# A change to a kernel

A Trainium2 kernel in Tile for eight cores. Each change is traced through the code before it is run; then its result is given, and at the end why.

## The inputs

From the reference program:

~~~python
D_MODEL = 1024
BATCH = 1
SEQ = 512
DEPTH = 1
CTX_LEN = 256
GRID_W = 64
NORM_EPS = 1e-6
A_GROUPS = 8
A_WIDTH = 1024
A_GW = A_WIDTH // A_GROUPS
A_CHUNK = 128
B_HEADS = 8
B_HEAD_DIM = 128
B_WIDTH = B_HEADS * B_HEAD_DIM
B_CHUNK = 64
SHORT_CONV = 3
D_FF = 2816
FFN_CONV = 3
OFF_K = 0
OFF_V = OFF_K + B_WIDTH
OFF_BA = OFF_V + B_WIDTH
OFF_Q = OFF_BA + 4 * B_HEADS
OFF_Z = OFF_Q + B_WIDTH
OFF_U = OFF_Z + B_WIDTH
OFF_AV = OFF_U + A_WIDTH
OFF_GA = OFF_AV + A_WIDTH
OFF_GB = OFF_GA + D_MODEL
IN_COLS = OFF_GB + D_MODEL
STATE_COLS = OFF_Q
kernel_name = 'hybrid_gmlp_gdn_dit_block'
_first_inputs = setup_float32
_narrow_inputs = setup_float32
~~~

The reference program's inputs, by name, type and shape, before any split over the cores:

~~~text
x: bfloat16 [1, 512, 1024]
c: bfloat16 [1, 1024]
ctx: bfloat16 [1, 256, 1024]
c_ctx: bfloat16 [1024]
w_mod: bfloat16 [1, 1024, 6144]
b_mod: bfloat16 [1, 6144]
norm1_g: bfloat16 [1, 1024]
w_in: bfloat16 [1, 1024, 8224]
conv_qkv: bfloat16 [1, 3, 3072]
a_log: bfloat16 [1, 2, 8]
dt_bias: bfloat16 [1, 2, 8]
onorm_g: bfloat16 [1, 128]
w_proj_b: bfloat16 [1, 1024, 1024]
a_ln_g: bfloat16 [1, 1024]
a_ln_b: bfloat16 [1, 1024]
a_ws: bfloat16 [1, 8, 128, 128]
a_bs: bfloat16 [1, 8, 128]
w_proj_a: bfloat16 [1, 1024, 1024]
w_out: bfloat16 [1, 1024, 1024]
norm2_g: bfloat16 [1, 1024]
w_up: bfloat16 [1, 1024, 5632]
ffn_conv_w: bfloat16 [1, 3, 2816]
ffn_conv_b: bfloat16 [1, 2816]
w_down: bfloat16 [1, 2816, 1024]
final_g: bfloat16 [1024]
~~~

## The kernel

This version passes the check below. Parts that the changes do not touch are left out, as marked.

~~~python
import numpy as np
import ml_dtypes
from concourse import mybir
import concourse.bass as bass
BF = mybir.dt.bfloat16
F32 = mybir.dt.float32
I32 = mybir.dt.int32
I16 = mybir.dt.int16
ALU = mybir.AluOpType
AF = mybir.ActivationFunctionType
G8 = [list(range(8))]
EPS = 1e-6
D = 1024
NB = 1056 + 1024
OFF_K, OFF_V, OFF_BA, OFF_Q = 0, 1024, 2048, 2080
OFF_Z, OFF_U, OFF_AV, OFF_GA = 3104, 4128, 5152, 6176
A8 = ("core_a", "core_b", "hbm")
LEVELS = [1, 2, 4, 8, 16, 32, 64]
def input_shard_spec():
    return {
        "x": (None, A8, None),
        "ctx": (None, A8, None),
# ... lines 23 to 32 left out
def _const_table():
# ... lines 34 to 38 left out
    def add(name, m):
        nonlocal pos
        cols[name] = (pos, pos + m.shape[1])
        pos += m.shape[1]
        mats.append(m.astype(np.float32))
    add("id", p == f)
    add("ones", np.ones((128, 128)))
    add("tf", p <= f)
# ... lines 47 to 58 left out
def kernel(tc, ins, outs):
    nc = tc.nc
    V, S, T, P = nc.vector, nc.scalar, nc.tensor, nc.gpsimd
# ... lines 62 to 69 left out
    def bank(name, shape, dt=F32, tag="b"):
        return ps.tile(shape, dt, name=name, tag=tag, bufs={"b": 5, "f": 2, "a": 1}[tag])
    cur = [eb]
    def tile(name, shape, dt=BF, pool=None, tag=None):
        return (pool or cur[0]).tile(shape, dt, name=name, **({"tag": tag, "bufs": 1} if tag else {}))
# ... lines 75 to 77 left out
    def C(name):
        a, b = ccol[name]
        return cst[:, a:b]
# ... lines 81 to 88 left out
    def rows(eng, t, r0, ap, n=128):
        k = ap.shape[-1] // n
        eng.dma_start(out=t[r0 : r0 + k, 0:n], in_=ap.rearrange("o (k p) -> (o k) p", p=n))
# ... lines 92 to 99 left out
    rows(nc.scalar, prn, 0, ins["norm1_g"])
    S.activation(one1[:], one1[:], AF.Tanh)
    rows(P, prn, 8, b_mod[:, bass.ds(pid * 256, 256)])
    alog = tile("alog", [128, 2])
    dtb = tile("dtb", [128, 2])
    P.dma_start(out=alog[:], in_=ins["a_log"].rearrange("o d h -> o (d h)").broadcast_to([128, 2]))
    P.dma_start(out=dtb[:], in_=ins["dt_bias"].rearrange("o d h -> o (d h)").broadcast_to([128, 2]))
    cvp = tile("cvp", [3, 3, 128])
    P.dma_start(out=cvp[:], in_=ins["conv_qkv"][0].rearrange("t (w c) -> t w c", w=3)[:, :, bass.ds(pid * 128, 128)])
    nc.scalar.dma_start(out=cst[:, 256:], in_=ctab[:, 256:])
    def wslice(name, off, n=128):
        t = tile(name, [128, 8, n], tag=name)
        d = nc.sync.dma_start(out=t[:], in_=w_in[:, bass.ds(pid * n + off, n)].rearrange("(k p) f -> p k f", p=128))
        return t, d
# ... lines 114 to 130 left out
    def ld(eng, out_, in_):
        later.append(eng.dma_start(out=out_, in_=in_))
# ... lines 133 to 137 left out
    lnb = tile("lnb", [128, 128])
    ld(nc.sync, lnb[:], ins["a_ln_b"].broadcast_to([128, 128]))
    ong = tile("ong", [128, 128])
    ld(nc.sync, ong[:], ins["onorm_g"].broadcast_to([128, 128]))
    wm2 = tile("wm2", [128, 8, 512])
    ld(nc.sync, wm2[:], w_mod[:, bass.ds(pid * 512 + 2048, 512)].rearrange("(k p) f -> p k f", p=128))
# ... lines 144 to 146 left out
    ld(nc.sync, ffp[3:4, 0:352], ins["ffn_conv_b"][:, :])
    r8 = lambda ap: ap.rearrange("o (k p) -> (o k) p", p=128)
    ld(nc.sync, prb[0:8, :], r8(ins["norm2_g"]))
    ld(nc.sync, prb[8:16, :], r8(ins["final_g"].rearrange("(o d) -> o d", o=1)))
    ld(nc.sync, prb[16:20, :], r8(b_mod[:, bass.ds(pid * 512 + 2048, 512)]))
    def big(name, src, k, n, pool=None):
        t = tile(name, [128, k, n], pool=pool)
        for h in range(0, k, 2):
            later.append(nc.sync.dma_start(out=t[:, h : h + 2, :], in_=src[h * 128 : (h + 2) * 128, :].rearrange("(k p) f -> p k f", p=128)))
        return t
# ... lines 157 to 162 left out
    m2g = tile("m2g", [128, 8, 4], F32, pool=sb)
    lsg = tile("lsg", [128, 8, 8], F32, pool=sb)
    gag = [tile(f"gag{j}", [128, 8, 64], pool=sb) for j in range(2)]
    usg = tile("usg", [128, 8, 64], pool=sb)
    og = tile("og", [128, 8, 64], pool=sb)
    allout = [xg, cg, m1g, m2g, lsg, *gag, usg, og]
    ccx = [None, None]
    def open_cc(stack, tiles):
        ccx[0] = stack.enter_context(tc.collective(replica_groups=G8, shared_outs=[t[:] for t in tiles], sems=len(tiles)))
        ccx[1] = iter(ccx[0].sems)
# ... lines 173 to 175 left out
        def __init__(self, ins):
            self.ins = ins
    def gather(dst, src, pat="R p f -> S p R f", rearr=False):
        cc = ccx[0]
        sem = next(ccx[1])
        n0 = len(nc.cur_bb.bb.instructions)
        inc = cc.remote_dma_broadcast_einops(dst, src, remote_sem=sem, **{"rearrange" if rearr else "repeat": pat})
        trig = [i_ for i_ in nc.cur_bb.bb.instructions[n0:] if isinstance(i_, mybir.InstRemoteDMABroadcastHostgenTriggerAnt)][-1]
        cc.wait_inc(sem, inc, acquire=[dst])
        return Trigger(trig)
    def order(i_, j_, cls=mybir.DependencyClass.NoSync):
        tc.add_manual_dep(i_.ins, j_.ins.name, mybir.DependencyInfo(cls, mybir.DependencyReason.DATA), reason="order")
        return i_
    def nosync(i_, j_):
        return order(i_, j_)
    def sync(i_, j_):
        return order(i_, j_, mybir.DependencyClass.Sync)
    def warm(n, after):
        p = bank("warm", [128, 512], F32, "f")
        for _ in range(n):
            after = nosync(T.matmul(p[:], C("id"), cst[:, 0:512], start=True, stop=True), after)
        return after
    def rsqrt(x, shape, name):
        y = tile(name + "_y", shape, F32)
        t = tile(name + "_t", shape, F32)
        V.tensor_scalar(t[:].bitcast(I32), x.bitcast(I32), 1, None, ALU.logical_shift_right)
        V.tensor_scalar(y[:].bitcast(I32), t[:].bitcast(I32), -1, 0x5F3759DF, ALU.mult, ALU.add)
        for _ in range(2):
            V.scalar_tensor_tensor(t[:], x, -0.5, y[:], ALU.mult, ALU.mult)
            V.tensor_tensor(t[:], t[:], y[:], ALU.mult)
            V.scalar_tensor_tensor(y[:], t[:], 1.5, y[:], ALU.add, ALU.mult)
        return y
# ... lines 208 to 212 left out
    def power(x, shape, name, e, op0=None, s0=0.0):
        y = tile(name, shape, F32)
        if op0 is not None:
            P.tensor_scalar(y[:], x, s0, None, op0)
            x = y[:]
        return y, P.tensor_tensor(y[:], x, pws[e][0 : shape[0], 0:1].broadcast_to(shape), ALU.pow)
    sqj = tile("sqj", [96, D], tag="sqj")
    ssa = tile("ssa", [96, 2], F32)
# ... lines 221 to 223 left out
    yz = [(l, d) for l in range(6) for d in range(2)]
    zero = lambda l, d: P.memset(Yt[d][l][:].rearrange("p a b -> p (a b)").bitcast(I32), 0)
    for l, d in yz[:4]:
        zero_i = zero(l, d)
# ... lines 228 to 231 left out
    th = tile("cth", [128, 16], F32)
    nosync(S.activation(th[:], pT[:, 0:16], AF.Tanh, scale=0.5), sq_i)
    V.scalar_tensor_tensor(th[:], th[:], 1.0, pT[:, 0:16], ALU.add, ALU.mult)
    cT = tile("cT", [128, 8, 2], pool=sb)
    cT_i = V.tensor_scalar(cT[:].rearrange("p k v -> p v k"), th[:].rearrange("p (v k) -> p v k", v=2), 0.5, None, ALU.mult)
    ssx = tile("ssx", [96, 1], F32)
    ssx_i = nosync(V.tensor_scalar(ssx[:], ssa[:, 0:1], ssa[:, 1:2], 1.0 / D, ALU.add, ALU.mult), cT_i)
    rsx, rsx_i = power(ssx[:], [96, 1], "rsx", -0.5)
    nosync(rsx_i, zero_i)
    xn = tile("xn", [96, D], tag="xn")
    xn_i = V.tensor_scalar(xn[:, 0:512], xin[:, 0:512], rsx[:], None, ALU.mult)
    xn2_i = S.activation(xn[:, 512:1024], xin[:, 512:1024], AF.Copy, scale=rsx[:])
    m1p = bank("m1p", [128, 2, 2])
    for j in range(2):
        for k in range(8):
            m1_i = T.matmul(m1p[:, j, :], wm1[:, k, j * 128 : (j + 1) * 128], cT[:, k, :], start=k == 0, stop=k == 7)
    pnp = bank("pnp", [128, 10], BF)
    nosync(T.transpose(pnp[:], prn[:, :], cst[0:10, 0:10]), m1_i)
    pN = tile("pN", [128, 10], F32)
    nosync(V.tensor_copy(pN[:], pnp[:]), xn_i)
    n1T, b1T = pN[:, 0:8], pN[:, 8:10]
    m1s = tile("m1s", [128, 2, 2], F32)
    V.tensor_tensor(m1s[:], m1p[:], b1T.unsqueeze(2).broadcast_to([128, 2, 2]), ALU.add)
    fl = lambda t: t[:].rearrange("p a b -> p (a b)")
    fl3 = lambda t: t[:].rearrange("p r a b -> p r (a b)")
    gather(m1g[:], fl(m1s))
    cxp = bank("cxp", [128, 8, 32], BF)
# ... lines 259 to 265 left out
    A1 = tile("A1", [128, 8, 2], F32)
    V.scalar_tensor_tensor(A1[:], m1v[:, 8:16, :], 1.0, n1T.unsqueeze(2).broadcast_to([128, 8, 2]), ALU.add, ALU.mult)
    xts = tile("xts", [128, 8, 64])
    cts = tile("cts", [128, 8, 32])
    ctf = tile("ctf", [128, 8, 32], F32)
    bc = lambda ap, n: ap.broadcast_to([128, 8, n])
    V.tensor_tensor(ctf[:], cxp[:], bc(A1[:, :, 1:2], 32), ALU.mult)
    V.tensor_tensor(cts[:], ctf[:], bc(m1v[:, 0:8, 1:2], 32), ALU.add)
    gather(fl3(cg), fl(cts))
    gate = None
    for k in range(8):
        if k % 2:
            ins_ = V.tensor_scalar(xts[:, k, :], xtp[k % 2][:, k // 2, :], A1[:, k, 0:1], m1v[:, k, 0:1], ALU.mult, ALU.add)
        else:
            ins_ = S.activation(xts[:, k, :], xtp[k % 2][:, k // 2, :], AF.Identity, scale=A1[:, k, 0:1], bias=m1v[:, k, 0:1])
        pgate = ins_
    gather(fl3(xg), fl(xts))
    def pg(i_):
        tc.add_manual_dep(i_.ins, pgate.ins.name, mybir.DependencyInfo(mybir.DependencyClass.Sync, mybir.DependencyReason.DATA), reason="keep the queue free")
        return i_
    def tok_mm(outf, h, nt, w, after=None):
        for t in range(nt):
            for k in range(8):
                i_ = T.matmul(outf(t), h[:, k, 128 * t : 128 * t + 128], w[:, k, :], start=k == 0, stop=k == 7)
                if after is not None:
                    order(i_, after)
        return i_
    pe = [None]
    def pe_order(i_):
        if pe[0] is not None:
            order(i_, pe[0])
        pe[0] = i_
        return i_
    def mm(o, l, r, start, stop):
        return pe_order(T.matmul(o, l, r, start=start, stop=stop))
    def tr(o, i_):
        return pe_order(T.transpose(o, i_, C("id")))
    fills = []
    def fill(n):
        for _ in range(min(n, len(fills))):
            fills.pop(0)()
    hx = tile("hx", [128, 8, 512])
    hc = tile("hc", [128, 8, 256])
# ... lines 309 to 313 left out
    wbs = tile("wbs", [128, 8, 4])
    wbs_i = pg(P.tensor_copy(wbs[:].unsqueeze(3), wba[:].rearrange("p k (c h) -> p k c h", h=8)[:, :, :, bass.ds(pid, 1)]))
    nosync(wbs_i, hc_i)
    for l, d in yz[4:]:
        nosync(zero(l, d), wbs_i)
    for k in range(8):
        hx_i = V.tensor_copy(hx[:, k, :].rearrange("p (r f) -> p r f", r=8), xg[:, :, k, :])
# ... lines 321 to 323 left out
    def proj_c(w, h, n, tag):
        st = {}
        def go(k):
            if k == 0:
                st["p"] = bank("pj", [128, n], F32, tag)
            mm(st["p"][:].rearrange("p (r f) -> p r f", r=8), w[:, k, :], h[:, :, k, :], k == 0, k == 7)
            if k == 7:
                st["r"] = eb.tile([128, n], BF, name="cvr", tag=f"cvr{n}", bufs=2)
                st["i"] = S.activation(st["r"][:], st["p"][:], AF.Copy)
        return st, [lambda k=k: go(k) for k in range(8)]
    def conv_c(st, wi, n, dst, tag, after=None):
        s2 = {}
        def go(k):
            r = st["r"]
            if k == 0:
                s2["y"] = bank("cv", [128, n], F32, tag)
            y = s2["y"]
            if k == 0:
                mm(y[:], dg[:, 3 * wi + 1, :], r[:], True, False)
            elif k == 1:
                mm(y[:, 1:n], dg[:, 3 * wi, :], r[:, 0 : n - 1], False, False)
            else:
                mm(y[:, 0 : n - 1], dg[:, 3 * wi + 2, :], r[:, 1:n], False, True)
                u = eb.tile([128, n], BF, name="cvu", tag=f"cvu{n}", bufs=2)
                t_ = s2["t"] = S.activation(u[:], y[:], AF.Tanh, scale=0.5)
                if after is not None:
                    nosync(t_, after[0])
                s2["v"] = V.scalar_tensor_tensor(dst, u[:], 1.0, y[:], ALU.add, ALU.mult)
        return s2, [lambda k=k: go(k) for k in range(3)]
    def run(ts):
        for t_ in ts:
            t_()
    def toks(src, n, nm, tag, evac):
        st = {}
        def go(t):
            if t == 0:
                st["tp"] = bank("tp" + nm, [128, n, 128], BF, tag)
            tr(st["tp"][:, t, :], src[:, t * 128 : (t + 1) * 128])
            if t == n - 1:
                evac(st["tp"])
        return [lambda t=t: go(t) for t in range(n)]
    def proj_tm(w, tag, st):
        def go(t, k):
            if t == 0 and k == 0:
                st["p"] = bank("pt", [128, 4, 128], F32, tag)
            st["i"] = mm(st["p"][:, t, :], hx[:, k, 128 * t : 128 * t + 128], w[:, k, :], k == 0, k == 7)
        return [lambda t=t, k=k: go(t, k) for t in range(4) for k in range(8)]
    def proj_cm(w, j0, tag, done):
        st = {}
        def go(b, k):
            if b == 0 and k == 0:
                st["p"] = bank("pu", [128, 512], F32, tag)
            mm(st["p"][:, 256 * b : 256 * b + 256].rearrange("p (r f) -> p r f", r=4), w[:, k, j0 : j0 + 128], xg[:, 4 * b : 4 * b + 4, k, :], k == 0, k == 7)
            if b == 1 and k == 7:
                done(st["p"])
        return [lambda b=b, k=k: go(b, k) for b in range(2) for k in range(8)]
    kT = tile("kT", [128, 768])
    qT = tile("qT", [128, 512])
    vT = tile("vT", [128, 768])
    st_kc, t_kc = proj_c(wk, cg, 256, "b")
# ... lines 384 to 389 left out
    for i in range(9):
        i_ = V.tensor_scalar(dg[:, i, :], C("id"), cvT[:, i // 3, i % 3 : i % 3 + 1], None, ALU.mult)
        if i > 2:
            order(i_, hx_i)
    run(conv_c(st_kc, 0, 256, kT[:, 0:256], "b")[1])
    xrp = bank("xrp", [128, 8, 64], BF, "b")
    xrp_0 = None
# ... lines 397 to 407 left out
    za = tile("za", [128, 6, 2], F32)
    V.tensor_tensor(za[:], bap[:, :, 2:4], dtb[:].unsqueeze(1).broadcast_to([128, 6, 2]), ALU.add)
    zab = tile("zab", [128, 6, 2], F32)
    zab_i = V.scalar_tensor_tensor(zab[:], za[:], -1.0, za[:], ALU.mult, ALU.min)
    tb = tile("tb", [128, 6, 2], F32)
    tb_i = S.activation(tb[:], bap[:, :, 0:2], AF.Tanh, scale=0.5)
    ze_i = S.activation(zab[:], zab[:], AF.Exp)
    kcv, t_ = conv_c(st_kx, 0, 512, kT[:, 256:768], "b")
    run(t_)
    nosync(kcv["t"], ze_i)
    order(kcv["v"], zab_i)
    eal = tile("eal", [128, 2], F32)
    nosync(S.activation(eal[:], alog[:], AF.Exp), pgate)
    zln = tile("zln", [128, 6, 2], F32)
    ln_i = nosync(S.activation(zln[:], zab[:], AF.Ln, bias=1.0), kcv["t"])
    nosync(ln_i, tb_i)
    lexp_i = nosync(S.activation(one1[:], one1[:], AF.Exp), ln_i)
    sq = tile("rksq", [128, 6, 128], tag="rksq")
    order(V.tensor_tensor(sq[:].rearrange("p t f -> p (t f)"), kT[:], kT[:], ALU.mult), zab_i)
# ... lines 427 to 438 left out
    njs = tile("njs", [128, 2, 6], F32)
    V.tensor_tensor(njs[:], beta[:], rk2[:].unsqueeze(1).broadcast_to([128, 2, 6]), ALU.mult)
    kk = []
    for t0, n in ((0, 4), (4, 2)):
# ... lines 443 to 447 left out
    kkj = tile("kkj", [128, 2, 6, 128], tag="kkj")
    kj = lambda d, a, n: njs[:, d, a : a + n].unsqueeze(2).broadcast_to([128, n, 128])
    ka_i = V.tensor_tensor(kkj[:, 0, 0:4, :], kk[0][:], kj(0, 0, 4), ALU.mult)
    kb_i = V.tensor_tensor(kkj[:, 0, 4:6, :], kk[1][:], kj(0, 4, 2), ALU.mult)
    V.scalar_tensor_tensor(zln[:], za[:], 0.0, zln[:], ALU.max, ALU.add)
    g = tile("g", [128, 2, 6], F32)
    g_i = V.scalar_tensor_tensor(
        g[:].rearrange("p d t -> p t d"), zln[:], -1.0, eal[:].unsqueeze(1).broadcast_to([128, 6, 2]), ALU.mult, ALU.mult
    )
    for i_ in (ka_i, kb_i):
        nosync(i_, g_i)
    st_vc, t_vc = proj_c(wv, cg, 256, "f")
    st_vx, t_vx = proj_c(wv, xg, 512, "f")
    run(t_vc)
    gt = tile("gt", [128, 2, 6, 128], tag="gt")
    E = tile("E", [128, 2, 6, 128])
# ... lines 464 to 474 left out
    gl = tile("gl", [128, 12])
    nosync(P.tensor_copy(gh[:], gf), gtp_i)
    gl_i = P.tensor_tensor(gl[:], gf, gh[:], ALU.subtract)
    qk4 = tile("qk4", [128, 6], F32)
    nosync(P.tensor_scalar(qk4[:], kss[:], 0.25, None, ALU.mult), gl_i)
    irk, _ = power(qk4[:], [128, 6], "irk", 0.5)
    for d in range(2):
# ... lines 482 to 485 left out
        e1 = bank("e1", [128, 4, 128])
        mm(e1[:], C("id"), C("nb" if d else "nf").unsqueeze(1).broadcast_to([128, 4, 128]), True, False)
        mm(e1[:], st, gt[:, d, 2:6, :], False, True)
        e_i = S.activation(E[:, d, 2:6, :], e1[:], AF.Exp)
        if d == 0:
            run(t_av[16:24])
    for t in (4, 5):
        nosync(S.activation(kkj[:, 1, t, :], kk[1][:, t - 4, :], AF.Copy, scale=njs[:, 1, t : t + 1]), e_i)
    for i_ in (ka_i, kb_i):
        nosync(i_, gtv_i)
    order(V.tensor_tensor(kkj[:, 1, 0:4, :], kk[0][:], kj(1, 0, 4), ALU.mult), gtv_i)
    cup = bank("cup", [128, 36])
# ... lines 498 to 501 left out
    ex_i = S.activation(ex[:].rearrange("p a d t -> p (a d t)"), cup[:], AF.Exp)
    nosync(ex_i, e_i)
    MT = tile("MT", [128, 2, 6, 128])
    for d in range(2):
# ... lines 506 to 512 left out
    run(t_av[24:32])
    va = tile("va", [128, 4, 128])
    lst = tile("lst", [128, 2, 4], F32)
    for t in range(4):
        g_i = S.activation(va[:, t, :], av["p"][:, t, :], AF.Gelu_apprx_tanh, accum_out=lst[:, 0, t : t + 1])
        nosync(g_i, ex_i)
    gelu_i = [g_i]
    Ti = [tile(f"Ti{d}", [128, 6, 128]) for d in range(2)]
    Ri = [tile(f"Ri{d}", [128, 6, 128]) for d in range(2)]
    idb = C("id").unsqueeze(1).broadcast_to([128, 6, 128])
    for d in range(2):
        nosync(P.tensor_copy(Ti[d][:], idb), hc_i)
        nosync(P.tensor_copy(Ri[d][:], idb), hc_i)
    def half(ap, hi, s):
        v = ap.rearrange("p m (b h s) -> p m b h s", h=2, s=s)
        return v[:, :, :, 1 if hi else 0, :]
    def wide(ap, s):
        return ap.rearrange("p (b s) -> p b s", s=s).unsqueeze(1).broadcast_to([128, 6, 64 // s, s])
    chains = {}
    def chained(key, i_):
        if key in chains:
            order(i_, chains[key])
        chains[key] = i_
        return i_
    def first_level(d):
        tcol = half(Ti[d][:], d == 1, 1)
        yp = bank("yp", [128, 6, 64, 1])
        for m in range(6):
            mm(yp[:, m], MT[:, d, m, :], tcol[:, m], True, True)
        chained("v", V.copy_predicated(tcol, wide(C(f"{'mb' if d else 'mf'}1").bitcast(I16), 1), yp[:]))
    def first_r(d):
        rcol, msk = half(Ri[d][:], d == 0, 1), C(f"{'mf' if d else 'mb'}1")
        if d:
            return chained("v", V.copy_predicated(rcol, wide(msk.bitcast(I16), 1), half(MT[:, d], d == 0, 1)))
        r1 = tile(f"r1{d}", [128, 6, 64, 1])
        P.tensor_tensor(r1[:], half(MT[:, d], d == 0, 1), wide(msk, 1), ALU.mult)
        return P.tensor_tensor(rcol, rcol, r1[:], ALU.add)
    Ys = {}
    def step_y(d, s):
        Y = Yt[d][LEVELS.index(s) - 1]
        tcol = half(Ti[d][:], d == 1, s)
        yp = bank("yp", [128, 6, 64 // s, s])
        for m in range(6):
            mm(yp[:, m], MT[:, d, m, :], tcol[:, m], True, True)
        chained("v", V.tensor_tensor(half(Y[:], d == 1, s), yp[:], wide(C(f"{'mb' if d else 'mf'}{s}"), s), ALU.mult))
        Ys[d] = Y
    pend = {}
    def pre_z(d, s):
        if s < 64:
            tcol = half(Ti[d][:], d == 1, s)
            zp = pend["z", d] = bank("zp", [128, 6, 64 // s, s])
            if d:
                mm(zp[:], C("id"), tcol, True, False)
    def step_z(d, s):
        if s == 64:
            return
        tcol, yc = half(Ti[d][:], d == 1, s), half(Ys[d][:], d == 1, s)
        zp = pend["z", d]
        for m in range(6):
            mm(zp[:, m], Ri[d][:, m, :], yc[:, m], d == 0, d == 0 or m == 5)
        if d:
            chained("s", S.copy(tcol, zp[:]))
        else:
            chained("v", V.tensor_tensor(tcol, tcol, zp[:], ALU.add))
    def step_w(d, s):
        rcol = half(Ri[d][:], d == 0, s)
        wp = bank("wp", [128, 6, 64 // s, s])
        if d:
            mm(wp[:], C("id"), rcol, True, False)
        for m in range(6):
            mm(wp[:, m], Ys[d][:, m, :], rcol[:, m], d == 0, d == 0 or m == 5)
        if d:
            chained("s", S.copy(rcol, wp[:]))
        else:
            chained("v", V.tensor_tensor(rcol, rcol, wp[:], ALU.add))
    ktok = tile("ktok", [128, 6, 128])
    nkg = tile("nkg", [128, 2, 6, 128])
    kd = tile("kd", [128, 2, 6, 128])
    vs = tile("vs", [128, 6, 128], tag="rksq")
    qtok = tile("qtok", [128, 4, 128])
    qg = tile("qg", [128, 2, 4, 128], tag="wq")
    QK = tile("QK", [128, 2, 4, 128], tag="xn")
    QKj = tile("QKj", [128, 2, 4, 128])
    qss = tile("rqss", [128, 4], F32)
    rq2 = tile("rq2", [128, 4], F32)
    col = lambda ap, n: ap.unsqueeze(2).broadcast_to([128, n, 128])
    def ev_k(tp):
        S.copy(ktok[:], tp[:])
        for d in range(2):
            nosync(P.tensor_tensor(nkg[:, d], ktok[:], col(nex[:, d], 6), ALU.mult), r0_i)
        for d in range(2):
            P.tensor_tensor(kd[:, d], ktok[:], col(jx[:, d], 6), ALU.mult)
    def ev_v(tp):
        for t in range(6):
            S.activation(vs[:, t, :], tp[:, t, :], AF.Copy, scale=irk[:, t : t + 1])
    def ev_q(tp):
        S.copy(qtok[:], tp[:])
        for d in range(2):
            P.tensor_tensor(qg[:, d], qtok[:], col(ex[:, 0, d, 2:6], 4), ALU.mult)
    qn = {}
    def q_norm(t):
        if t == 0:
            sq = tile("rqsq", [128, 4, 128])
            V.tensor_tensor(sq[:].rearrange("p t f -> p (t f)"), qT[:], qT[:], ALU.mult)
            qn["sq"], qn["p"] = sq, bank("rqssp", [128, 4], F32, "f")
        mm(qn["p"][:, t : t + 1], qn["sq"][:, t, :], C("ones")[:, 0:1], True, True)
        if t == 3:
            V.tensor_scalar(qss[:], qn["p"][:], 4 * EPS, None, ALU.add)
            V.tensor_scalar(rq2[:], qss[:], 16384.0 * EPS, None, ALU.mult)
    def qk_mm(t):
        if t == 0:
            qn["k"] = bank("qk", [128, 4, 128], F32, "f")
        mm(qn["k"][:, t, :], kT[:, (t + 2) * 128 : (t + 3) * 128], qT[:, t * 128 : (t + 1) * 128], True, True)
    def qk_done(d, h):
        for t in (2 * h, 2 * h + 1):
            S.activation(QKj[:, d, t, :], qn["k"][:, t, :], AF.Copy, scale=js[:, d, t + 2 : t + 3])
        if h:
            P.tensor_tensor(QK[:, d], QKj[:, d], E[:, d, 2:6, :], ALU.mult)
    st_q, t_q = proj_c(wq, xg, 512, "f")
    lt = {}
    awT = tile("awT", [128, 128])
    pB = tile("pB", [128, 34], F32, pool=sb)
    sc = tile("sc", [128, 128])
    def mix_a():
        p = bank("awp", [128, 128], BF, "f")
        tr(p[:], aw[:])
        S.copy(awT[:], p[:])
    def mix_b():
        p = bank("scp", [128, 128], F32, "f")
        mm(p[:], lnb[:], awT[:], True, False)
        mm(p[:], C("ones")[0:1, :], absr[:], False, True)
        S.copy(sc[:], p[:])
    def late_a():
        p = bank("prbp", [128, 34], BF, "f")
        pe_order(T.transpose(p[:, 0:21], prb[:], cst[0:21, 0:21]))
        for j in range(3):
            pe_order(T.transpose(p[:, 22 + 4 * j : 26 + 4 * j], ffp[:, j * 128 : (j + 1) * 128], cst[0:4, 0:4]))
        S.copy(pB[:, 0:21], p[:, 0:21])
        S.copy(pB[:, 22:34], p[:, 22:34])
    zs_ = {}
    t_z = proj_tm(wz, "a", zs_)
    zz = tile("zz", [128, 4, 128])
    zt = tile("zt", [128, 4, 128])
    def z_done():
        p = zs_["p"]
        S.activation(zt[:], p[:], AF.Tanh, scale=0.5)
        for t in range(4):
            V.scalar_tensor_tensor(zz[:, t], zt[:, t], 1.0, p[:, t], ALU.add, ALU.mult)
        P.tensor_tensor(zz[:], zz[:], ong[:].unsqueeze(1).broadcast_to([128, 4, 128]), ALU.mult)
    def zf(n):
        return [t_z.pop(0) for _ in range(n)]
    fills += t_vx[4:] + t_q
    fills += toks(kT, 6, "k", "f", ev_k)
    fills += conv_c(st_vc, 1, 256, vT[:, 0:256], "f", gelu_i)[1]
    fills += zf(3)
    fills += conv_c(st_vx, 1, 512, vT[:, 256:768], "f", gelu_i)[1]
    fills += zf(2)
    fills += conv_c(st_q, 2, 512, qT[:], "f", gelu_i)[1]
    fills += zf(3)
    fills += toks(vT, 6, "v", "f", ev_v)
    fills += zf(2)
    fills += toks(qT, 4, "q", "f", ev_q)
    fills += zf(2)
    fills += [lambda t=t: q_norm(t) for t in range(4)]
    fills += [late_a] + zf(1) + [mix_a] + zf(1)
    fills += [lambda t=t: qk_mm(t) for t in range(4)] + [mix_b]
    first_level(0)
    r0_i = first_r(0)
    run(t_vx[:4])
    first_level(1)
    fill(2)
    step_y(0, 2)
    first_r(1)
    fill(2)
    step_y(1, 2)
    fill(2)
    for n_, s in enumerate(LEVELS[1:]):
        pre_z(0, s)
        pre_z(1, s)
        step_z(0, s)
        fill(1)
        step_w(0, s)
        fill(2)
        step_z(1, s)
        fill(2)
        if s < 64:
            step_y(0, 2 * s)
        fill(2)
        step_w(1, s)
        fill(1)
        if s < 64:
            step_y(1, 2 * s)
        fill(2)
        if n_ == 0:
            vsq = tile("vsq", [128, 128])
            for t in range(4):
                S.activation(vsq[:], va[:, t, :], AF.Square, accum_out=lst[:, 1, t : t + 1])
            gather(lsg[:], fl(lst))
    uT = tile("uT", [128, 512])
    gs = tile("gs", [128, 2, 512], tag="wk")
    t_u = proj_cm(wu, 0, "f", lambda p: S.activation(uT[:], p[:], AF.Gelu_apprx_tanh))
    def g_done(p, j):
        S.activation(gs[:, j, :], p[:], AF.Tanh, scale=0.5)
        gather(gag[j][:], gs[:, j, :], "R p (S f) -> S p R f", True)
    t_g = [t_ for j in range(2) for t_ in proj_cm(wg, j * 128, "f", lambda p, j=j: g_done(p, j))]
    A2 = tile("A2", [128, 8], F32, pool=sb)
    vln = tile("vln", [128, 4, 128])
    us = tile("us", [128, 4, 128])
    m2v = m2g[:].rearrange("p r j -> p (r j)")
    def late_m(j):
        if j == 0:
            lt["m"] = bank("m2p", [128, 4], F32, "a")
        for k in range(8):
            mm(lt["m"][:, j : j + 1], wm2[:, k, j * 128 : (j + 1) * 128], cT[:, k, 0:1], k == 0, k == 7)
    def late_done():
        m2s = tile("m2s", [128, 4], F32)
        V.tensor_tensor(m2s[:], lt["m"][:], pB[:, 16:20], ALU.add)
        gather(m2g[:], m2s[:])
        V.scalar_tensor_tensor(A2[:], m2v[:, 16:24], 1.0, pB[:, 0:8], ALU.add, ALU.mult)
    def ln_stats():
        lsum = tile("lsum", [128, 8], F32)
        nosync(V.tensor_reduce(lsum[:], lsg[:].rearrange("p r f -> p f r"), axis=mybir.AxisListType.X, op=ALU.add), lt['sv'])
        V.tensor_scalar(lsum[:], lsum[:], 1.0 / D, None, ALU.mult)
        lvar = tile("lvar", [128, 4], F32)
        P.tensor_tensor(lvar[:], lsum[:, 0:4], lsum[:, 0:4], ALU.mult)
        P.tensor_tensor(lvar[:], lsum[:, 4:8], lvar[:], ALU.subtract)
        lrs, _ = power(lvar[:], [128, 4], "lrs", -0.5, ALU.add, EPS)
        lt['s'], lt['r'] = lsum, lrs
    def ln_apply():
        lsum, lrs = lt['s'], lt['r']
        for t in range(4):
            nosync(V.tensor_scalar(vln[:, t, :], va[:, t, :], lsum[:, t : t + 1], lrs[:, t : t + 1], ALU.subtract, ALU.mult), lt['on'])
    def mix_c():
        p = bank("smp", [128, 4, 128], F32, "f")
        for t in range(4):
            mm(p[:, t, :], vln[:, t, :], awT[:], True, True)
        V.scalar_tensor_tensor(us[:], p[:], pB[:, 20:21], sc[:].unsqueeze(1).broadcast_to([128, 4, 128]), ALU.mult, ALU.add)
        V.tensor_tensor(us[:].rearrange("p t f -> p (t f)"), us[:].rearrange("p t f -> p (t f)"), uT[:], ALU.mult)
        gather(usg[:], us[:].rearrange("p t f -> p (t f)"), "R p (S f) -> S p R f", True)
    WU = tile("WU", [128, 2, 6, 256])
    AT = tile("AT", [128, 2, 6, 128], tag="gt")
    GT = tile("GT", [128, 2, 4, 128], tag="sqj")
    St = tile("St", [128, 2, 6, 128], tag="kkj")
    orders = ([0, 1, 2, 3, 4, 5], [1, 0, 5, 4, 3, 2])
    def wu_part(i, n=0):
        for d in range(2):
            fill(n * d)
            m0 = min(orders[d][i], orders[d][i + 1])
            wu_p = bank("wup", [128, 2, 256])
            for e in range(2):
                mm(wu_p[:, e, 0:128], Ri[d][:, m0 + e, :], nkg[:, d, m0 + e, :], True, True)
                mm(wu_p[:, e, 128:256], Ri[d][:, m0 + e, :], vs[:, m0 + e, :], True, True)
            (S.copy if d else V.tensor_copy)(WU[:, d, m0 : m0 + 2, :], wu_p[:])
    def at_part(i, n=0):
        for d in range(2):
            fill(n * d)
            m = orders[d][i]
            ap_ = bank("atp", [128, 128])
            mm(ap_[:], WU[:, d, m, 0:128], kd[:, d, m, :], True, True)
            V.scalar_tensor_tensor(AT[:, d, m, :], C("id"), ex[:, 2, d, m : m + 1], ap_[:], ALU.mult, ALU.add)
    def st_part(i):
        for d in range(2):
            m = orders[d][i]
            sp = bank("sp", [128, 128])
            mm(sp[:], kd[:, d, m, :], WU[:, d, m, 128:256], True, i == 0)
            if i > 0:
                mm(sp[:], AT[:, d, m, :], St[:, d, m, :], False, True)
            nxt = orders[d][i + 1]
            if d:
                S.copy(St[:, d, nxt, :], sp[:])
            else:
                lt["sv"] = V.tensor_copy(St[:, d, nxt, :], sp[:])
    def gt_part(i):
        for d in range(2):
            m = orders[d][i]
            gp = bank("gtp", [128, 128])
            mm(gp[:], qg[:, d, m - 2, :], C("id"), True, False)
            mm(gp[:], WU[:, d, m, 0:128], QK[:, d, m - 2, :], False, True)
            S.copy(GT[:, d, m - 2, :], gp[:])
    so = tile("so", [128, 4], F32)
    osq = tile("osq", [128, 2, 128])
    on = tile("on", [128, 4, 128])
    ops = {}
    def out_part(t):
        op = ops[t] = bank("op", [128, 128])
        mm(op[:], QK[:, 0, t, :], WU[:, 0, t + 2, 128:256], True, False)
        mm(op[:], QK[:, 1, t, :], WU[:, 1, t + 2, 128:256], False, False)
        mm(op[:], GT[:, 0, t, :], St[:, 0, t + 2, :], False, False)
        mm(op[:], GT[:, 1, t, :], St[:, 1, t + 2, :], False, True)
        S.activation(osq[:, t % 2], op[:], AF.Square, accum_out=so[:, t : t + 1])
        lt['on'] = V.tensor_tensor(on[:, t, :], op[:], zz[:, t, :], ALU.mult)
    fill(len(fills))
    fills += t_z + [z_done] + t_u + t_g
    fill(2)
    wu_part(0, 2)
    qk_done(0, 0)
    fill(4)
    wu_part(2)
    qk_done(0, 1)
    fill(6)
    at_part(1)
    st_part(0)
    qk_done(1, 0)
    fill(3)
    wu_part(4)
    qk_done(1, 1)
    fill(4)
    st_part(1)
    at_part(2, 1)
    fill(5)
    st_part(2)
    at_part(3)
    gt_part(3)
    fill(2)
    gt_part(2)
    fill(3)
    st_part(3)
    ln_stats()
    at_part(4)
    gt_part(4)
    gt_part(5)
    fill(1)
    st_part(4)
    out_part(1)
    out_part(2)
    fill(1)
    out_part(0)
    out_part(3)
    ln_apply()
    om = tile("om", [128, 4], F32)
    P.tensor_tensor(om[:, 1:3], so[:, 1:3], rq2[:, 1:3], ALU.add)
    ors = tile("ors", [128, 4], F32)
    P.tensor_tensor(ors[:, 1:3], om[:, 1:3], pws[-0.5][:, 0:1].broadcast_to([128, 2]), ALU.pow)
    om3, so3, rq3, or3 = [t_[:, 0:4:3] for t_ in (om, so, rq2, ors)]
    P.tensor_tensor(om3, so3, rq3, ALU.add)
    P.tensor_tensor(or3, om3, pws[-0.5][:, 0:1].broadcast_to([128, 2]), ALU.pow)
    dgo = tile("dgo", [128, 4, 128])
    for t in (1, 2, 0, 3):
        V.tensor_scalar(dgo[:, t, :], C("id"), ors[:, t : t + 1], 64.0 * 128.0**-0.5, ALU.mult, ALU.mult)
    fill(12)
    otp = bank("otp", [128, 512])
    for t in (1, 2, 0, 3):
        mm(otp[:, t * 128 : t * 128 + 128], on[:, t, :], dgo[:, t, :], True, True)
    oT = tile("oT", [128, 512])
    S.copy(oT[:, 0:256], otp[:, 0:256])
    S.copy(oT[:, 256:512], otp[:, 256:512])
    gather(og[:], oT[:], "R p (S f) -> S p R f", True)
    mix_c()
    for j in range(4):
        late_m(j)
        fill(2)
    late_done()
    fill(len(fills))
    wu_src = ins["w_up"][0].rearrange("(k p) f -> p k f", p=128)
    yts = [(d, l) for l in range(6) for d in range(2)]
    def ytile(i_, name, shape):
        return tile(name, shape, pool=sb, tag="Y%d%d" % yts[i_])
    wup = [[], []]
    for e in range(2):
        for i in range(4):
            t_ = ytile(4 * e + i, f"wup{e}{i}", [128, 2, 352])
            nc.sync.dma_start(out=t_[:], in_=wu_src[:, 2 * i : 2 * i + 2, bass.ds(pid * 352 + 2816 * e, 352)])
            wup[e].append(t_)
    wdt = []
    for i in range(4):
        t_ = ytile(8 + i, f"wd{i}", [128, 3, 256])
        c = slice(256 * i, 256 * i + 256)
        nc.sync.dma_start(out=t_[:, 0:2, :], in_=ins["w_down"][0][0:256, c].rearrange("(k p) f -> p k f", p=128))
        nc.sync.dma_start(out=t_[0:96, 2, :], in_=ins["w_down"][0][256:352, c])
        wdt.append(t_)
    wupk = lambda e, k, a, n: wup[e][k // 2][:, k % 2, a : a + n]
    def proj64(w, src, tag):
        p = bank("p64", [128, 8, 64], F32, tag)
        for c in range(8):
            for k in range(8):
                mm(p[:, c, :], w[:, k, c * 128 : (c + 1) * 128], src[:, k, :], k == 0, k == 7)
        return p
    yap = proj64(wpa, usg, "f")
    mixa = tile("mixa", [128, 8, 64], pool=sb)
    mixa_i = V.scalar_tensor_tensor(mixa[:], gag[0][:], 1.0, yap[:], ALU.add, ALU.mult)
    es2.close()
    es1.close()
    lb = es.enter_context(tc.sbuf_pool(name="lb", bufs=1, reuse_waits="tile"))
    cur[0] = lb
    later.clear()
    mixb = tile("mixb", [128, 8, 64])
    x1 = tile("x1", [128, 8, 64], F32)
    xa = tile("xa", [128, 8, 64])
    q2 = tile("n2q", [128, 8, 64])
    act = [tile(f"act{h}", [128, 3, 256]) for h in range(2)]
    zpart = [tile("zpart0", [128, 8, 256])] + [tile(f"zpart1{i}", [128, 4, 256]) for i in range(2)]
    h2g = [tile(f"h2g{i}", [128, 8, 2, 64]) for i in range(4)]
    zg = [tile("zg0", [128, 8, 8, 32])] + [tile(f"zg1{i}", [128, 8, 4, 32]) for i in range(2)]
    fin = [tile("fin0", [32, 8, D])] + [tile(f"fin1{h}", [32, 8, D // 2]) for h in range(2)]
    r2g = tile("r2g", [128, 8, 64], F32)
    open_cc(es, h2g + [r2g] + zg + fin)
    hv = [slice(0, 4), slice(4, 8)]
    zero2 = tile("zero2", [128, 2, 64])
    V.memset(zero2[:], 0.0)
    onesf = tile("onesf", [64, 128], F32)
    V.memset(onesf[:], 1.0)
    idf = tile("idf", [64, 64], F32)
    V.tensor_copy(idf[:], C("id")[0:64, 0:64])
    sh2 = tile("sh2", [128, 8])
    V.tensor_copy(sh2[:], m2v[:, 8:16])
    gH = tile("gH", [128, 8], F32)
    V.tensor_scalar(gH[:], m2v[:, 0:8], 0.5, None, ALU.mult)
    gA = tile("gA", [128, 8], F32)
    V.tensor_tensor(gA[:], gH[:], A2[:], ALU.mult)
    xA = tile("xA", [128, 8, 64], F32)
    P.tensor_tensor(xA[:], xT[:], A2[:].unsqueeze(2).broadcast_to([128, 8, 64]), ALU.mult)
    def proj64h(w, src, h):
        p = bank("p64", [128, 4, 64])
        for c in range(4):
            for k in range(8):
                mm(p[:, c, :], w[:, k, (4 * h + c) * 128 : (4 * h + c + 1) * 128], src[:, k, :], k == 0, k == 7)
        return p
    for h in range(2):
        p = proj64h(wpb, og, h)
        mb_i = V.scalar_tensor_tensor(mixb[:, hv[h]], gag[1][:, hv[h]], 1.0, p[:], ALU.add, ALU.mult)
        if h:
            nosync(mb_i, mx_i)
        mx_i = V.tensor_tensor(mixb[:, hv[h]], mixa[:, hv[h]], mixb[:, hv[h]], ALU.add)
    pq = [bank("p64q", [128, 2, 64]) for _ in range(4)]
    for h in range(4):
        mm(pq[h][:], C("id"), zero2[:], True, False)
    for kh in range(2):
        for h in range(4):
            p = pq[h]
            ks = (2 * h, 2 * h + 1)
            for k2 in ks:
                for k in range(4 * kh, 4 * kh + 4):
                    mm(p[:, k2 % 2, :], wo[:, k, k2 * 128 : (k2 + 1) * 128], mixb[:, k, :], False, k == 7 and k2 % 2 == 1)
            if kh == 0:
                continue
            for k2 in ks:
                V.scalar_tensor_tensor(xa[:, k2, :], p[:, k2 % 2, :], gA[:, k2 : k2 + 1], xA[:, k2, :], ALU.mult, ALU.add)
            h2_i = gather(fl3(h2g[h]), xa[:, 2 * h : 2 * h + 2, :].rearrange("p a b -> p (a b)"))
            for k2 in ks:
                S.activation(x1[:, k2, :], p[:, k2 % 2, :], AF.Copy, scale=gH[:, k2 : k2 + 1])
    for h in range(2):
        V.tensor_tensor(x1[:, hv[h]], x1[:, hv[h]], xT[:, hv[h]], ALU.add)
        S.activation(q2[:, hv[h]], x1[:, hv[h]], AF.Square)
    cab = tile("cab", [128, 2, 3], F32)
    V.memset(cab[:], 0.0)
    cap = bank("cap", [128, 2, 3, 64], F32, "f")
    for e in range(2):
        for j in range(3):
            n = 128 if j < 2 else 96
            for k in range(8):
                mm(cap[0:n, e, j, :], wupk(e, k, j * 128, n), sh2[:, k : k + 1].broadcast_to([128, 64]), k == 0, k == 7)
    V.tensor_copy(cab[:, :, 0:2], cap[:, :, 0:2, 0])
    V.tensor_copy(cab[0:96, :, 2:3], cap[0:96, :, 2:3, 0])
    pv = pB[:, 22:34].rearrange("p (j t) -> p j t", t=4)
    ca = cab[:, 0, :]
    aB = tile("aB", [128, 3], F32)
    V.tensor_tensor(aB[:], pv[:, :, 0], pv[:, :, 1], ALU.add)
    V.tensor_tensor(aB[:], aB[:], pv[:, :, 2], ALU.add)
    V.tensor_tensor(aB[:], aB[:], ca, ALU.mult)
    V.tensor_tensor(aB[:], aB[:], pv[:, :, 3], ALU.add)
    aE = tile("aE", [128, 2, 3], F32)
    for h in range(2):
        V.scalar_tensor_tensor(aE[:, h, :], pv[:, :, 2 * h], -1.0, ca, ALU.mult, ALU.mult)
        V.tensor_tensor(aE[:, h, :], aE[:, h, :], aB[:], ALU.add)
    HN = [128, 128, 96]
    def mean_rms(q, n, name, after):
        p = bank(name + "p", [n, 1], F32, "f")
        for k in range(8):
            mm(p[:], q[:, k, :], C("ones")[:, 0:1], k == 0, k == 7)
        m = tile(name + "m", [n, 1], F32)
        V.tensor_scalar(m[:], p[:], 1.0 / D, EPS, ALU.mult, ALU.add)
        y, y_i = power(m[:], [n, 1], name, -0.5)
        nosync(y_i, after)
        return y
    ups = {}
    def up_mm(e, h, j, ks):
        n, b0, w = HN[j], 31 * h if e == 0 else 32 * h, 33 - e
        if 0 in ks:
            ups[e, h, j] = bank("fa" if e == 0 else "fb", [128, 8, w])
        p = ups[e, h, j]
        for k in ks:
            mm(p[0:n], wupk(e, k, j * 128, n), h2g[k // 2][:, :, k % 2, b0 : b0 + w], k == 0, k == 7)
    K8 = tuple(range(8))
    def up_a(h, j, ks=K8):
        up_mm(0, h, j, ks)
        b0, n = 31 * h, HN[j]
        u = lb.tile([128, 8, 33], F32, name="fa_u", tag="fa_u", bufs=2)
        V.tensor_tensor(u[0:n], ups[0, h, j][0:n], r2g[0:n, :, b0 : b0 + 33], ALU.mult)
        a = lb.tile([128, 8, 32], F32, name="fa_s", tag="fa_s", bufs=2)
        cw = [pv[0:n, j, t : t + 1] for t in range(4)]
        S.activation(a[0:n], u[0:n, :, h : h + 32], AF.Identity, scale=cw[1], bias=aB[0:n, j : j + 1])
        e0_ = 31 * h
        S.activation(a[0:n, :, e0_ : e0_ + 1], u[0:n, :, 32 * h : 32 * h + 1], AF.Identity, scale=cw[1], bias=aE[0:n, h, j : j + 1])
        if h == 0:
            V.scalar_tensor_tensor(a[0:n, :, 1:32], u[0:n, :, 0:31], cw[0], a[0:n, :, 1:32], ALU.mult, ALU.add)
# ... lines 1008 to 1011 left out
        ga = lb.tile([128, 256], BF, name="ga", tag="ga", bufs=2)
        S.activation(ga[0:n], a[0:n].rearrange("p r f -> p (r f)"), AF.Gelu_apprx_tanh)
        return ga
    def up_b(h, j, ga, ks=K8):
        up_mm(1, h, j, ks)
        n = HN[j]
        bb = lb.tile([128, 8, 32], F32, name="fb_s", tag="fb_s", bufs=2)
        V.tensor_tensor(bb[0:n], ups[1, h, j][0:n], r2g[0:n, :, 32 * h : 32 * h + 32], ALU.mult)
        bf = bb[0:n].rearrange("p r f -> p (r f)")
        if h == 1 and j == 2:
            V.scalar_tensor_tensor(act[h][0:n, j, :], bf, cab[0:n, 1, j : j + 1], ga[0:n], ALU.add, ALU.mult)
        else:
            P.tensor_scalar(bf, bf, cab[0:n, 1, j : j + 1], None, ALU.add)
            P.tensor_tensor(act[h][0:n, j, :], bf, ga[0:n], ALU.mult)
    def down(h, c, dp, js):
        for j in js:
            mm(dp[:], wdt[c // 2][0 : HN[j], j, c % 2 * 128 : c % 2 * 128 + 128], act[h][0 : HN[j], j, :], j == 0, j == 2)
        if 2 not in js:
            return
        z = zpart[1 + c // 4][:, c % 4, :] if h else zpart[0][:, c, :]
        if c % 2:
            S.activation(z, dp[:], AF.Copy, scale=m2v[:, 24 + c : 25 + c])
        else:
            V.tensor_scalar(z, dp[:], m2v[:, 24 + c : 25 + c], None, ALU.mult)
    x2, q3, xo, fo = [[tile(f"{nm}{h}", [128, 8, 32] if nm != "fo" else [32, 8, 128], F32 if nm == "x2" else BF) for h in range(2)] for nm in ("x2", "q3", "xo", "fo")]
    def zsum(h, z, c):
        n = c.stop - c.start
        zs = bank("zs", [128, n, 32], F32, "f")
        for r in range(8):
            mm(zs[:], C("id"), z[:, r], r == 0, r == 7)
        x_i = V.tensor_tensor(x2[h][:, c], zs[:], x1[:, c, 32 * h : 32 * h + 32], ALU.add)
        S.activation(q3[h][:, c], x2[h][:, c], AF.Square)
        V.tensor_tensor(xo[h][:, c], x2[h][:, c], pB[:, 8 + c.start : 8 + c.stop].unsqueeze(2).broadcast_to([128, n, 32]), ALU.mult)
        return x_i
    def final(h, r3, after=None):
# ... lines 1047 to 1050 left out
        if after is not None:
            nosync(f_i, after)
        fo_i = S.activation(fo[h][:, 4:8], fps[1][:], AF.Copy, scale=r3[:])
        if h == 0:
            gather(fin[0][:], fo[0][:].rearrange("p a b -> p (a b)"))
# ... lines 1056 to 1085 left out
    for c in range(8):
# ... lines 1087 to 1090 left out
        if c % 4 == 3:
            z = 1 + c // 4
            zg_i = gather(zg[z][:], zpart[z][:], "R p c (S f) -> S p R c f", True)
    rms3 = lambda h: mean_rms(q3[h], 32, f"r3{h}", zg_i)
    for i in range(2):
        zsum(0, zg[0][:, :, 4 * i : 4 * i + 4], slice(4 * i, 4 * i + 4))
# ... lines 1097 to 1107 left out
~~~

## The check

Each version is built for the chip and then run in the instruction-level simulator with its race detector on. The run must end, and the outputs must be finite and agree with the reference within bounds. A version can fail by a data race, a semaphore race, a deadlock, NaN or inf, wrong values, a read of memory that it has not written, or a refusal by the build. The simulator fills memory that was never written with NaN and refuses most reads of bytes that still belong to an earlier tile. Tile gives a tile its slot at its first write; tiles of one tag take their slots in the order in which the code first writes them, while other ready work may be reordered; a deadlock over slots is found when the kernel is built.

## Change 1, to the kernel above

~~~diff
--- before.py
+++ after.py
@@ -653,22 +653,22 @@
     t_z = proj_tm(wz, "a", zs_)
     zz = tile("zz", [128, 4, 128])
     zt = tile("zt", [128, 4, 128])
-    def z_done():
-        p = zs_["p"]
-        S.activation(zt[:], p[:], AF.Tanh, scale=0.5)
-        for t in range(4):
-            V.scalar_tensor_tensor(zz[:, t], zt[:, t], 1.0, p[:, t], ALU.add, ALU.mult)
-        P.tensor_tensor(zz[:], zz[:], ong[:].unsqueeze(1).broadcast_to([128, 4, 128]), ALU.mult)
+    def z_tanh():
+        S.activation(zt[:], zs_["p"][:], AF.Tanh, scale=0.5)
+    def z_gate(t):
+        V.scalar_tensor_tensor(zz[:, t], zt[:, t], 1.0, zs_["p"][:, t], ALU.add, ALU.mult)
+        if t == 3:
+            P.tensor_tensor(zz[:], zz[:], ong[:].unsqueeze(1).broadcast_to([128, 4, 128]), ALU.mult)
     def zf(n):
         return [t_z.pop(0) for _ in range(n)]
     fills += t_vx[4:] + t_q
     fills += toks(kT, 6, "k", "f", ev_k)
     fills += conv_c(st_vc, 1, 256, vT[:, 0:256], "f", gelu_i)[1]
-    fills += zf(3)
+    fills += zf(2)
     fills += conv_c(st_vx, 1, 512, vT[:, 256:768], "f", gelu_i)[1]
+    fills += zf(1)
+    fills += conv_c(st_q, 2, 512, qT[:], "f", gelu_i)[1]
     fills += zf(2)
-    fills += conv_c(st_q, 2, 512, qT[:], "f", gelu_i)[1]
-    fills += zf(3)
     fills += toks(vT, 6, "v", "f", ev_v)
     fills += zf(2)
     fills += toks(qT, 4, "q", "f", ev_q)
@@ -731,22 +731,24 @@
         V.scalar_tensor_tensor(A2[:], m2v[:, 16:24], 1.0, pB[:, 0:8], ALU.add, ALU.mult)
     def ln_stats():
         lsum = tile("lsum", [128, 8], F32)
-        nosync(V.tensor_reduce(lsum[:], lsg[:].rearrange("p r f -> p f r"), axis=mybir.AxisListType.X, op=ALU.add), lt['sv'])
+        V.tensor_reduce(lsum[:], lsg[:].rearrange("p r f -> p f r"), axis=mybir.AxisListType.X, op=ALU.add)
         V.tensor_scalar(lsum[:], lsum[:], 1.0 / D, None, ALU.mult)
         lvar = tile("lvar", [128, 4], F32)
         P.tensor_tensor(lvar[:], lsum[:, 0:4], lsum[:, 0:4], ALU.mult)
         P.tensor_tensor(lvar[:], lsum[:, 4:8], lvar[:], ALU.subtract)
         lrs, _ = power(lvar[:], [128, 4], "lrs", -0.5, ALU.add, EPS)
-        lt['s'], lt['r'] = lsum, lrs
+        lnm = tile("lnm", [128, 4], F32)
+        P.tensor_tensor(lnm[:], lsum[:, 0:4], lrs[:], ALU.mult)
+        P.tensor_scalar(lnm[:], lnm[:], -1.0, None, ALU.mult)
+        lt['s'], lt['r'] = lnm, lrs
     def ln_apply():
-        lsum, lrs = lt['s'], lt['r']
         for t in range(4):
-            nosync(V.tensor_scalar(vln[:, t, :], va[:, t, :], lsum[:, t : t + 1], lrs[:, t : t + 1], ALU.subtract, ALU.mult), lt['on'])
+            S.activation(vln[:, t, :], va[:, t, :], AF.Identity, scale=lt['r'][:, t : t + 1], bias=lt['s'][:, t : t + 1])
     def mix_c():
         p = bank("smp", [128, 4, 128], F32, "f")
         for t in range(4):
             mm(p[:, t, :], vln[:, t, :], awT[:], True, True)
-        V.scalar_tensor_tensor(us[:], p[:], pB[:, 20:21], sc[:].unsqueeze(1).broadcast_to([128, 4, 128]), ALU.mult, ALU.add)
+        nosync(V.scalar_tensor_tensor(us[:], p[:], pB[:, 20:21], sc[:].unsqueeze(1).broadcast_to([128, 4, 128]), ALU.mult, ALU.add), dgo_i)
         V.tensor_tensor(us[:].rearrange("p t f -> p (t f)"), us[:].rearrange("p t f -> p (t f)"), uT[:], ALU.mult)
         gather(usg[:], us[:].rearrange("p t f -> p (t f)"), "R p (S f) -> S p R f", True)
     WU = tile("WU", [128, 2, 6, 256])
@@ -802,12 +804,14 @@
         S.activation(osq[:, t % 2], op[:], AF.Square, accum_out=so[:, t : t + 1])
         lt['on'] = V.tensor_tensor(on[:, t, :], op[:], zz[:, t, :], ALU.mult)
     fill(len(fills))
-    fills += t_z + [z_done] + t_u + t_g
+    fills += t_z + [z_tanh] + t_u[:4] + [lambda: z_gate(0)] + t_u[4:7] + [lambda: z_gate(1)]
+    fills += t_u[7:10] + [lambda: z_gate(2)] + t_u[10:13] + [lambda: z_gate(3)] + t_u[13:] + t_g
     fill(2)
     wu_part(0, 2)
     qk_done(0, 0)
     fill(4)
     wu_part(2)
+    ln_stats()
     qk_done(0, 1)
     fill(6)
     at_part(1)
@@ -827,7 +831,6 @@
     gt_part(2)
     fill(3)
     st_part(3)
-    ln_stats()
     at_part(4)
     gt_part(4)
     gt_part(5)
@@ -838,7 +841,6 @@
     fill(1)
     out_part(0)
     out_part(3)
-    ln_apply()
     om = tile("om", [128, 4], F32)
     P.tensor_tensor(om[:, 1:3], so[:, 1:3], rq2[:, 1:3], ALU.add)
     ors = tile("ors", [128, 4], F32)
@@ -848,8 +850,9 @@
     P.tensor_tensor(or3, om3, pws[-0.5][:, 0:1].broadcast_to([128, 2]), ALU.pow)
     dgo = tile("dgo", [128, 4, 128])
     for t in (1, 2, 0, 3):
-        V.tensor_scalar(dgo[:, t, :], C("id"), ors[:, t : t + 1], 64.0 * 128.0**-0.5, ALU.mult, ALU.mult)
-    fill(12)
+        dgo_i = V.tensor_scalar(dgo[:, t, :], C("id"), ors[:, t : t + 1], 64.0 * 128.0**-0.5, ALU.mult, ALU.mult)
+    ln_apply()
+    fill(10)
     otp = bank("otp", [128, 512])
     for t in (1, 2, 0, 3):
         mm(otp[:, t * 128 : t * 128 + 128], on[:, t, :], dgo[:, t, :], True, True)
~~~

### Trace

**Step 1. Hunks in order.**
- `z_done` is split into `z_tanh` (writes `zt`) and `z_gate(t)` (V writes `zz[:, t]`). The Pool multiply by `ong` runs only at `t == 3`. `z_tanh` and `z_gate(t)` read PSUM bank "pt", tag "a", bufs 1.
- The `zf` counts change from 3, 2, 3 to 2, 1, 2, and `st_q`'s conv keeps its place between them.
- `ln_stats` loses the NoSync edge to `lt['sv']` and gains the tile `lnm` [128, 4] F32. `lt['s']` now holds `lnm`.
- `ln_apply` moves from V `tensor_scalar` to S Identity with scale and bias.
- `mix_c` gains a NoSync edge to `dgo_i`.
- The refill list interleaves `z_tanh`, `t_u` and the four `z_gate` closures.
- `ln_stats()` moves up to after `wu_part(2)`. `ln_apply()` moves down to after the `dgo` loop. `fill(12)` becomes `fill(10)`.

**Step 2. How many `t_z` closures remain.** `proj_tm` returns one closure for each t in 4 and k in 8, so 32. `zf` pops when the lists are built. Before the change it popped 3+2+3+2+2+1+1 = 14, leaving 18. After it pops 2+1+2+2+2+1+1 = 11, leaving 21. `fill(len(fills))` drains whatever was queued, so the new list starts empty at index 1.

**Step 3. Positions in the new list.**
- `t_z`: 1 to 21
- `z_tanh`: 22
- `t_u[:4]`: 23 to 26
- `z_gate(0)`: 27
- `t_u[4:7]`: 28 to 30
- `z_gate(1)`: 31
- `t_u[7:10]`: 32 to 34
- `z_gate(2)`: 35
- `t_u[10:13]`: 36 to 38
- `z_gate(3)`: 39
- `t_u[13:]`: 40 to 42 (`proj_cm` gives 2 × 8 = 16)
- `t_g`: 43 to 74

**Step 4. Closures popped before each reader of `zz`.** The only readers outside the gate closures are in `out_part`: `V.tensor_tensor(on[:, t, :], op[:], zz[:, t, :], ALU.mult)`. The running count is:
- `fill(2)`: 2
- `wu_part(0, 2)`: `fill(0)` at d=0, `fill(2)` at d=1, giving 4
- `fill(4)`: 8
- `wu_part(2)` has n=0, so still 8
- `fill(6)`: 14
- `at_part(1)` adds nothing
- `fill(3)`: 17
- `wu_part(4)` adds nothing
- `fill(4)`: 21
- `at_part(2, 1)`: `fill(1)` at d=1, giving 22
- `fill(5)`: 27
- `fill(2)` after `gt_part(3)`: 29
- `fill(3)` after `gt_part(2)`: 32
- `fill(1)` after `gt_part(5)`: 33
- then `st_part(4)`, `out_part(1)`, `out_part(2)`
- `fill(1)`: 34
- then `out_part(0)`, `out_part(3)`

As a check on the method, the old list had `z_done` at 19, popped inside the `fill(4)` that reaches 21. That is ahead of every `out_part`, which agrees with the passing version.

**Step 5. Are all four gates traced before the readers?** At count 33, `z_gate(0)` (27) and `z_gate(1)` (31) have run. `z_gate(2)` (35) and `z_gate(3)` (39) have not. `out_part(1)` reads `zz[:, 1]`, which is written but has not been multiplied by `ong`. `out_part(2)` reads `zz[:, 2]`, and no instruction emitted so far writes those bytes. At count 34 `out_part(0)` reads a slice without `ong`, and `out_part(3)` reads `zz[:, 3]`, also unwritten. Both missing gates are popped only in the later `fill(10)`.

**Step 6. Could scheduling put the writes first?** Dependencies come from the order in which the code traces accesses. A read traced before a write becomes write-after-read, so the later `z_gate(2)` is held behind the read and not the reverse. `zz` owns its slot from `z_gate(0)` on, so the allocation is valid, but columns 256 to 511 of its 512 bf16 columns are unwritten. No earlier printed writer of `zz` exists; its only writers are the gate closures and the Pool multiply at t == 3. The finding stands: a read of unwritten bytes, on every schedule.

**Step 7. Bank "a".** `late_m(0)` takes "m2p" in the one slot of tag "a". By then 34 + 10 = 44 closures are popped, past `z_gate(3)` at 39, so the last reader of "pt" is traced earlier. No slot cycle appears.

**Step 8. `uT` before `mix_c`.** `t_u` ends at 42 and its `done` writes `uT` there. 44 covers it. Two "f" banks are then wanted: the open "pu" of `t_g` (43) and "smp". Tag "f" has two, so this fits.

**Step 9. LayerNorm in the new form.** `lnm = -(mean * rstd)`, and Identity gives `va * rstd + lnm`, equal to `(va - mean) * rstd`. The scale and bias are [128, 1] fp32 pointers in SBUF. The Trainium skill's page "ScalarE: Activation LUTs" allows per-partition pointer operands for both. Pool reads and writes only SBUF for `lnm`. `lrs` is written by `power` before it. Values are sound.

**Step 10. `ln_stats` moved up.** `lsg` is gathered in the level loop at `n_ == 0`, traced long before, and `cc.wait_inc(..., acquire=[dst])` guards it. The V reduce may wait there on remote data. What the remote cores need to send (`lst`) comes from `va` squares traced earlier on each core, so no cross-core cycle forms. Losing the `lt['sv']` edge removes only a queue-order hint.

**Step 11. `dgo_i`.** It is bound in the loop before `mix_c()` is called, and the closure looks the name up at call time. The edge runs from a later instruction to an earlier one on the same V queue, so there is no cycle.

**Step 12. Gather order.** `gag[0]` would be sent after closure 58. After `late_m`'s four `fill(2)` the count is 52, so `m2g` now precedes it, where before (54 against 51) it followed. Each call takes the next `sem` and waits on that same one, and all cores run the same code. The reordering is consistent.

**Step 13. Weighing.** The certain fault is `out_part(2)` reading `zz[:, 2]` two closures before its gate. `out_part(3)` repeats it. The missing `ong` factor on slices 0 and 1 would be wrong values, but slice 2 is a harder fault. The unwritten bytes are NaN fill, so NaN would travel through `on`, `otp`, `oT` and `og` if the read itself were not what gets reported. The root and first event is the read of never-written memory, so the version is expected to fail that way, with NaN as the nearest alternative label.

Verdict before the run: it reads memory that it has not written, or goes out of bounds (chance of passing: 3 in 100).

### Result

The version read memory that it had not written, or went out of bounds.

~~~text
concourse.bass_interp.WorkerFailure: Worker process crashed during simulation: 1 (exit code 1), 2 (exit code 1), 3 (exit code 1), 6 (exit code 1), 8 (exit code 1)
Worker 1 raised RuntimeError: Attempt to read data for sbuf tensor zz_626 (id: 126) accessed memory that's uninitialized
(The other workers' errors are in this exception's `raised`, and on stderr.)
~~~

## Trying a fix

Steps 4 and 5 found it: `zz_626` is the tile `zz`. By `out_part(2)` 33 closures are popped, and `z_gate(2)` at 35 and `z_gate(3)` at 39 are not. A repair can place all four gates, with the `ong` multiply, at or below 33.

~~~diff
--- before.py
+++ after.py
@@ -805,6 +805,6 @@
         lt['on'] = V.tensor_tensor(on[:, t, :], op[:], zz[:, t, :], ALU.mult)
     fill(len(fills))
-    fills += t_z + [z_tanh] + t_u[:4] + [lambda: z_gate(0)] + t_u[4:7] + [lambda: z_gate(1)]
-    fills += t_u[7:10] + [lambda: z_gate(2)] + t_u[10:13] + [lambda: z_gate(3)] + t_u[13:] + t_g
+    fills += t_z + [z_tanh] + t_u[:2] + [lambda: z_gate(0)] + t_u[2:3] + [lambda: z_gate(1)]
+    fills += t_u[3:4] + [lambda: z_gate(2)] + t_u[4:5] + [lambda: z_gate(3)] + t_u[5:] + t_g
     fill(2)
     wu_part(0, 2)
~~~

The gates now stand at 25, 27, 29 and 31, so the fill that reaches 32 traces the last gate and the `ong` multiply ahead of `out_part(1)`. The list keeps 74 closures and `t_u` still ends at 42, so `uT`, the "f" banks and bank "a" are met as in the trace. The risk left is a fault in the moved LayerNorm or in the reordered gathers that the crash hid; the trace found none. Chance of passing: 88 in 100.

The patched version passed the check.

The run confirms that with the gates at 25, 27, 29 and 31 the version passes; the patched version was not run on a chip. This cures the fault: each slice of `zz`, multiplied by `ong`, is traced before every `out_part`. It gives up part of the spacing: one `t_u` closure between gates where the change had three, and two between `z_tanh` and the first gate where it had four. The moved LayerNorm and the gather order passed only together with the rest.

## Why change 1 failed

The rule is Tile's tracking of dependencies by the order of the traced accesses: a read depends only on writers traced before it. The check adds that a version can fail by a read of memory that it has not written.

Before the change one closure, `z_done`, wrote all four slices and issued the `ong` multiply. It stood at 19, ahead of every `out_part`, and that place alone protected the readers.

By the code a chip would be harmed too: two slices would hold leftover bytes and the other two would lack the `ong` factor (not run).

The trace in hindsight. The forecast was right, and by the real cause. Steps 3 to 5 decided it, and step 6 rightly turned the late gates into writes ordered after the reads; recounted, these steps hold. The second fault that the trace named, slices 0 and 1 read without `ong`, is absent from the patched version, where `z_gate(3)` comes before every `out_part`. The pass also settles in the simulator the doubts on the new `ln_apply`, the earlier `ln_stats`, the `dgo_i` edge and the later `gag[0]` gather. None of the steps that decided it used left-out lines.

To carry over. When producer closures are spread through a list drained by counted `fill` calls, number each one and compare it with the closures popped before each direct reader; one traced after its reader is ordered behind it.
